# A change to a kernel

A Trainium2 kernel in Tile. Each change is traced through the code before it is run; then its result is given, and at the end why.

## The inputs

From the reference program:

~~~python
D_MODEL = 2048
BATCH = 1
SEQ = 512
DEPTH = 1
D_MIX = D_MODEL
N_MIXERS = 4
MIX_W = D_MIX // N_MIXERS
IN_COLS = 6 * MIX_W
S5_GROUP_CH = 16
S5_GROUPS = MIX_W // S5_GROUP_CH
S5_STATE = 64
CONV_WIDTH = 31
LRU_HEADS = 8
LRU_HEAD_DIM = MIX_W // LRU_HEADS
LRU_CONV_WIDTH = 4
LRU_C = 8.0
POOL_WINDOWS = (2, 4, 8, 16)
POOL_GROUP_W = MIX_W // len(POOL_WINDOWS)
FFN_DIM = 5504
FFN_CONV_WIDTH = 3
EPS = 1e-6
kernel_name = "hybrid_parallel_s5_conformer_rglru_pool"
_first_inputs = setup_inputs
_narrow_inputs = setup_inputs
~~~

The reference program's inputs, by name, type and shape:

~~~text
x: float32 [1, 512, 2048]
norm_mix_g: float32 [1, 2048]
w_in: float32 [1, 2048, 3072]
s5_lam_re: float32 [1, 32, 64]
s5_lam_im: float32 [1, 32, 64]
s5_log_step: float32 [1, 32]
s5_b_re: float32 [1, 32, 64, 16]
s5_b_im: float32 [1, 32, 64, 16]
s5_c_re: float32 [1, 32, 16, 64]
s5_c_im: float32 [1, 32, 16, 64]
s5_d: float32 [1, 512]
s5_w_glu: float32 [1, 512, 512]
s5_b_glu: float32 [1, 512]
cv_w_dw: float32 [1, 31, 512]
cv_b_dw: float32 [1, 512]
cv_ln_g: float32 [1, 512]
cv_ln_b: float32 [1, 512]
cv_w_pw: float32 [1, 512, 512]
cv_b_pw: float32 [1, 512]
lru_w_conv: float32 [1, 4, 512]
lru_b_conv: float32 [1, 512]
lru_w_r: float32 [1, 8, 64, 64]
lru_b_r: float32 [1, 512]
lru_w_i: float32 [1, 8, 64, 64]
lru_b_i: float32 [1, 512]
lru_lam: float32 [1, 512]
pool_w: float32 [1, 4, 128, 128]
pool_scale: float32 [1, 512]
w_out: float32 [1, 2048, 2048]
norm_ffn_g: float32 [1, 2048]
ffn_w_up: float32 [1, 2048, 11008]
ffn_w_dw: float32 [1, 3, 5504]
ffn_b_dw: float32 [1, 5504]
ffn_w_down: float32 [1, 5504, 2048]
norm_final_g: float32 [2048]
~~~

## The kernel

This version passes the check below.

~~~python
import numpy as np
import concourse.bacc as _bacc
import concourse.bass as bass
import concourse.tile as tile
from concourse import mybir
from concourse.bass_utils import run_bass_kernel_spmd as _run
F32 = mybir.dt.float32
F32R = mybir.dt.float32r
I32 = mybir.dt.int32
AF = mybir.ActivationFunctionType
ALU = mybir.AluOpType
ADD, SUB, MUL = ALU.add, ALU.subtract, ALU.mult
P = 128
D = 2048
S = 512
KT = D // P
MW = 512
FFN = 5504
NF = FFN // P
EPS = 1e-6
CW = 31
PACK = [
    ("g_ffn", 16), ("g_fin", 16), ("mask", 2),
    ("s5_d", 4), ("s5_b_glu", 4), ("cv_w", 4 * CW), ("cv_b", 4), ("ln_g", 4), ("ln_b", 4),
    ("b_pw", 4), ("lru_w", 16), ("lru_b", 4), ("lru_br", 4), ("lru_bi", 4), ("lru_lam", 4),
    ("pool_s", 4), ("f_w", 3 * NF), ("f_b", NF), ("rc", 16), ("eye", 128),
]
OFF = {}
_o = 0
for _n, _w in PACK:
    OFF[_n] = (_o, _w)
    _o += _w
NPACK = _o
NS = 272
MAGIC = 12582912.0
HALF1 = 22
class Kernel:
    def __init__(self, tc, a, out):
        self.tc, self.nc, self.a, self.out = tc, tc.nc, a, out
        self.gens = []
    def prm(self, name, i=0, n=1):
        o, _ = OFF[name]
        return self.par[:, o + i:o + i + n]
    def tt(self, out, x, y, op, eng=None):
        (eng or self.nc.vector).tensor_tensor(out, x, y, op=op)
    def stt(self, out, x, s, y, op0, op1):
        self.nc.vector.scalar_tensor_tensor(out, x, s, y, op0=op0, op1=op1)
    def ts(self, out, x, s0, s1, op0, op1=None, eng=None):
        eng = eng or self.nc.vector
        if op1 is None:
            eng.tensor_scalar(out, x, s0, None, op0=op0)
        else:
            eng.tensor_scalar(out, x, s0, s1, op0=op0, op1=op1)
    def act(self, out, x, f, scale=1.0, bias=0.0):
        self.nc.scalar.activation(out, x, f, scale=scale, bias=bias)
    def tmp(self, tag, w=512, dt=F32, pool=None):
        self.nt += 1
        return (pool or self.tp).tile([P, w], dt, tag=tag, name=f"{tag}_{self.nt}")
    def at(self, i, dt=F32R):
        self.nt += 1
        return self.ap.tile([P, S], dt, tag=f"A{i}", name=f"A{i}_{self.nt}")
    def mt(self, i, dt=F32):
        self.nt += 1
        return self.mp.tile([P, S], dt, tag=f"M{i}", name=f"M{i}_{self.nt}")
    def pa(self, w=512):
        self.nt += 1
        return self.psA.tile([P, w], F32, tag="a", name=f"pa{self.nt}")
    def pb(self, w=512):
        self.nt += 1
        return self.psB.tile([P, w], F32, tag="b", name=f"pb{self.nt}")
    def mm(self, ps, l, r, start, stop):
        self.nc.tensor.matmul(ps, lhsT=l, rhs=r, start=start, stop=stop)
    def mm3(self, ps, lh, ll, rh, rl, start, stop):
        self.mm(ps, lh, rh, start, False)
        self.mm(ps, lh, rl, False, False)
        self.mm(ps, ll, rh, False, stop)
    def split_to(self, hi, lo, src, scale=None):
        if scale is None:
            self.nc.scalar.copy(hi, src)
            self.tt(lo, src, hi.bitcast(F32), SUB)
        else:
            self.act(hi, src, AF.Copy, scale=scale)
            self.stt(lo, src, scale, hi.bitcast(F32), MUL, SUB)
    def split(self, src, tag):
        hi, lo = self.tmp(tag + "h", dt=F32R), self.tmp(tag + "l", dt=F32R)
        self.split_to(hi, lo, src)
        return hi, lo
    def plan(self, srcs):
        self.srcs, self.staged, self.used = srcs, {}, 0
    def stage_upto(self, n):
        n = min(n, len(self.srcs))
        while len(self.staged) < n:
            i = len(self.staged)
            with self.tc.high_priority(self.hp):
                raw = self.wp.tile([P, 1024], F32, tag="raw", name=f"raw{i}")
                src = self.srcs[i]
                dst = raw if src.ndim == 2 else raw.rearrange("p (k c)->p k c", k=src.shape[1])
                hi = self.wp.tile([P, 1024], F32R, tag="hi", name=f"hi{i}")
                lo = self.wp.tile([P, 1024], F32R, tag="lo", name=f"lo{i}")
                if i == 0:
                    for k in range(2):
                        c = slice(512 * k, 512 * k + 512)
                        self.nc.sync.dma_start(raw[:, c], src[:, k])
                        self.split_to(hi[:, c], lo[:, c], raw[:, c])
                else:
                    self.nc.sync.dma_start(dst, src)
                    self.split_to(hi, lo, raw)
            self.staged[i] = (hi, lo)
    def chunk(self):
        self.stage_upto(self.used + 2)
        c = self.staged[self.used]
        self.used += 1
        return c
    def add(self, gen, weight):
        self.gens.append((gen, weight))
    def pump(self, budget):
        idle = 0
        while budget > 0 and self.gens and idle < len(self.gens):
            g, w = self.gens.pop(0)
            self.gens.append((g, w))
            try:
                for n in range(w):
                    cost = next(g)
                    if cost is None:
                        idle += 1
                        break
                    idle = 0
                    budget -= cost
            except StopIteration:
                self.gens.pop()
                idle = 0
    def finish(self, gen):
        self.gens = [(g, w) for g, w in self.gens if g is not gen]
        for _ in gen:
            pass
    def rstd_bc(self, acc, n, dst):
        nc = self.nc
        ps = self.pb()
        for t in range(4):
            self.mm(ps[:, t:t + 1], acc[:, t * P:(t + 1) * P], self.ones[:, 0:1], True, True)
        r = self.tmp("tiny", 16, pool=self.cp)
        v, s, y, w = r[:, 0:4], r[:, 4:8], r[:, 8:12], r[:, 12:16]
        self.ts(v, ps[:, 0:4], 1.0 / n, EPS, MUL, ADD)
        self.act(s, v, AF.Sqrt)
        nc.vector.reciprocal(y, s)
        self.tt(w, y, y, MUL)
        self.tt(w, w, v, MUL)
        self.ts(w, w, -0.5, 1.5, MUL, ADD)
        self.tt(y, y, w, MUL)
        ps2 = self.pb()
        for t in range(4):
            self.mm(ps2[:, t * P:(t + 1) * P], y[:, t:t + 1].broadcast_to([P, P]), self.prm("eye", 0, 128), True, True)
        nc.scalar.copy(dst, ps2)
    def exp_acc(self, out, x, k, r, t, d, ki):
        self.ts(k, x, 1.4426950408889634, MAGIC, MUL, ADD)
        yield 400
        self.ts(k, k, MAGIC, None, SUB)
        self.stt(r, k, -0.693359375, x, MUL, ADD)
        yield 800
        self.stt(r, k, 2.12194440e-4, r, MUL, ADD)
        self.act(t, r, AF.Tanh, scale=0.5)
        self.ts(d, t, -1.0, 1.0, MUL, ADD)
        yield 800
        self.nc.vector.reciprocal(d, d)
        yield 1900
        self.stt(out, t, 1.0, d, ADD, MUL)
        self.ts(k, k, 127.0, 0.0, ADD, ALU.max)
        yield 800
        self.ts(k, k, 255.0, 8388608.0, ALU.min, MUL)
        self.nc.vector.tensor_copy(ki, k)
        yield 800
        self.tt(out, out, ki.bitcast(F32), MUL)
        yield 400
    def s5_prep(self):
        nc, a = self.nc, self.a
        V = nc.vector
        with self.tc.tile_pool(name="prep", bufs=1) as pp:
            cnt = [0]
            def T(w=NS, dt=F32):
                cnt[0] += 1
                return pp.tile([P, w], dt, name=f"pr{cnt[0]}")
            self.BB = [self.mt(12 + e).rearrange("p (r c)->p r c", r=2) for e in range(2)]
            self.CC = [self.mt(14 + e).rearrange("p (r c)->p r c", r=2) for e in range(2)]
            lam = pp.tile([P, 3, NS], F32, name="lamp")
            nc.sync.dma_start(lam, a["s5_lam"])
            bch = pp.tile([P, 2, 256], F32, name="bch")
            nc.sync.dma_start(bch, a["s5_bch"])
            bst = pp.tile([P, 2, 256], F32, name="bst")
            nc.sync.dma_start(bst, a["s5_bst"])
            cst = pp.tile([P, 2, 256], F32, name="cst")
            nc.sync.dma_start(cst, a["s5_cst"])
            lr, li, ls = lam[:, 0], lam[:, 1], lam[:, 2]
            k, r, t, d, st = T(), T(), T(), T(), T()
            ki = T(dt=I32)
            yield from self.exp_acc(st, ls, k, r, t, d, ki)
            ar, th = T(), T()
            self.tt(ar, lr, st, MUL)
            self.tt(th, li, st, MUL)
            yield 1200
            self.ts(k, th, 0.15915494309189535, MAGIC, MUL, ADD)
            self.ts(k, k, MAGIC, None, SUB)
            yield 800
            self.stt(th, k, -6.28125, th, MUL, ADD)
            self.stt(th, k, -1.9350051879882812e-3, th, MUL, ADD)
            yield 800
            self.stt(th, k, -3.0199159819e-7, th, MUL, ADD)
            self.ts(th, th, -3.1415925, 3.1415925, ALU.max, ALU.min)
            yield 800
            sn, sh = T(), T()
            self.act(sn, th, AF.Sin)
            self.act(sh, th, AF.Sin, scale=0.5)
            em, ea, q2 = T(), T(), T()
            self.act(t, ar, AF.Tanh, scale=0.5)
            self.ts(d, t, -1.0, 1.0, MUL, ADD)
            yield 400
            V.reciprocal(d, d)
            yield 1900
            self.stt(em, t, 2.0, d, MUL, MUL)
            self.ts(ea, em, 1.0, None, ADD)
            yield 800
            self.stt(q2, sh, 2.0, sh, MUL, MUL)
            cb = T()
            self.ts(cb, q2, -1.0, 1.0, MUL, ADD)
            yield 800
            br, bi, zr = T(), T(), T()
            self.tt(br, ea, cb, MUL)
            self.tt(bi, ea, sn, MUL)
            yield 800
            self.tt(zr, em, cb, MUL)
            self.tt(zr, zr, q2, SUB)
            yield 800
            den, cr, ci, w = T(), T(), T(), T()
            self.tt(den, lr, lr, MUL)
            self.tt(w, li, li, MUL)
            self.tt(den, den, w, ADD)
            yield 1200
            V.reciprocal(den, den)
            yield 1900
            self.tt(cr, zr, lr, MUL)
            self.tt(w, bi, li, MUL)
            self.tt(cr, cr, w, ADD)
            yield 1200
            self.tt(cr, cr, den, MUL)
            self.tt(ci, bi, lr, MUL)
            self.tt(w, zr, li, MUL)
            yield 1200
            self.tt(ci, ci, w, SUB)
            self.tt(ci, ci, den, MUL)
            yield 800
            pr, pi = br[:, 0:16], bi[:, 0:16]
            w1, w2 = T(16), T(16)
            for lev in range(8):
                nr, nni, ni = self.PW[:, lev, 0], self.PW[:, lev, 1], self.PW[:, lev, 2]
                self.tt(w1, pr, pr, MUL)
                self.tt(w2, pi, pi, MUL)
                self.tt(nr, w1, w2, SUB)
                self.stt(ni, pr, 2.0, pi, MUL, MUL)
                self.stt(nni, pr, -2.0, pi, MUL, MUL)
                pr, pi = nr, ni
                yield 600
            def cmul(o_r, o_i, xr, xi, yr, yi, wa):
                self.tt(o_r, xr, yr, MUL, nc.gpsimd)
                self.tt(wa, xi, yi, MUL, nc.gpsimd)
                self.tt(o_r, o_r, wa, SUB, nc.gpsimd)
                self.tt(o_i, xr, yi, MUL, nc.gpsimd)
                self.tt(wa, xi, yr, MUL, nc.gpsimd)
                self.tt(o_i, o_i, wa, ADD, nc.gpsimd)
            wa = T(256)
            BB = self.BB
            cmul(BB[1][:, 0], BB[1][:, 1], cr[:, 16:NS], ci[:, 16:NS], bch[:, 0], bch[:, 1], wa)
            yield 10
            cmul(BB[0][:, 0], BB[0][:, 1], br[:, 16:NS], bi[:, 16:NS], BB[1][:, 0], BB[1][:, 1], wa)
            yield 10
            v3 = lambda x: x.rearrange("p (j h)->p j h", h=16)
            bc = lambda x: x[:, 0:16].unsqueeze(2).broadcast_to([P, 16, 16])
            wb = v3(T(256))
            br2, bi2 = v3(T(256)), v3(T(256))
            cmul(br2, bi2, bc(cr), bc(ci), v3(bst[:, 0]), v3(bst[:, 1]), wb)
            yield 10
            CC = self.CC
            cl, cl2 = v3(CC[0][:, 1]), v3(CC[1][:, 1])
            cmul(v3(CC[0][:, 0]), cl, bc(br), bc(bi), v3(cst[:, 0]), v3(cst[:, 1]), wb)
            cmul(v3(CC[1][:, 0]), cl2, bc(br), bc(bi), v3(CC[0][:, 0]), cl, wb)
            nc.scalar.mul(cl, cl, -1.0)
            nc.scalar.mul(cl2, cl2, -1.0)
            yield 10
            b32 = pp.tile([P, 2, 16, 32], F32, name="b32")
            c32 = pp.tile([P, 2, 2, 16, 32], F32, name="c32")
            nc.gpsimd.memset(b32, 0.0)
            nc.gpsimd.memset(c32, 0.0)
            for gp in range(2):
                h, c = slice(64 * gp, 64 * gp + 64), slice(16 * gp, 16 * gp + 16)
                nc.scalar.copy(b32[h, 0, :, c], br2[h])
                nc.scalar.copy(b32[h, 1, :, c], bi2[h])
                nc.scalar.copy(c32[h, 0, 0, :, c], v3(cst[:, 0])[h])
                nc.scalar.mul(c32[h, 0, 1, :, c], v3(cst[:, 1])[h], -1.0)
                nc.scalar.copy(c32[h, 1, 0, :, c], v3(CC[0][:, 0])[h])
                nc.scalar.copy(c32[h, 1, 1, :, c], cl[h])
            ps = self.pb()
            for m in range(2):
                for j in range(16):
                    q, jj = divmod(j, 4)
                    o = ps[32 * jj:32 * jj + 32, 128 * m + 32 * q:128 * m + 32 * q + 32]
                    self.mm(o, b32[:, 0, j], c32[:, m, 0, j], True, False)
                    self.mm(o, b32[:, 1, j], c32[:, m, 1, j], False, True)
            yield 10
            for jj in range(4):
                rows = slice(32 * jj, 32 * jj + 32)
                for m, t, o in ((0, 0, 0), (1, 0, 64), (0, 1, 64)):
                    c0 = o + 32 * (jj % 2)
                    src = ps[rows, 128 * m:128 * m + 128].rearrange("p (q c)->p q c", q=4)
                    dh, dl = (x[rows, :, t, c0:c0 + 32] for x in (self.Dh, self.Dl))
                    nc.scalar.copy(dh, src)
                    self.tt(dl, src, dh.bitcast(F32), SUB)
                yield 600
    def s5_main(self):
        nc = self.nc
        sp = self.s5p
        for q in range(4):
            u = self.mixed[q]
            uh = sp.tile([P, 2, 256], F32R, tag="uh", name=f"uh{q}")
            ul = sp.tile([P, 2, 256], F32R, tag="ul", name=f"ul{q}")
            u3 = u.rearrange("p (t i)->p t i", t=2)
            nc.scalar.copy(uh, u3)
            self.tt(ul, u3, uh.bitcast(F32), SUB)
            yield 600
            bh = sp.tile([P, 2, 2, 2, 64], F32R, tag="bh", name=f"bh{q}")
            bl = sp.tile([P, 2, 2, 2, 64], F32R, tag="bl", name=f"bl{q}")
            for e in range(2):
                for gp in range(2):
                    m = self.prm("mask", gp)
                    self.ts(bh[:, e, :, gp], self.BB[e][:, :, 64 * q:64 * q + 64], m, None, MUL)
                    self.stt(bl[:, e, :, gp], self.BB[e][:, :, 64 * q:64 * q + 64], m, bh[:, e, :, gp].bitcast(F32), MUL, SUB)
                yield 800
            X = sp.tile([P, 4, 2, 257], F32, tag="X", name=f"X{q}")
            nc.gpsimd.memset(X[:, :, :, 0:1], 0.0)
            for jj in range(4):
                rows = slice(32 * jj, 32 * jj + 32)
                ps = self.pb().rearrange("p (r i)->p r i", r=2)
                for ri in range(2):
                    for e in range(2):
                        l_h, l_l = bh[rows, e, ri], bl[rows, e, ri]
                        self.mm3(ps[:, ri], l_h, l_l, uh[rows, e], ul[rows, e], e == 0, e == 1)
                nc.scalar.copy(X[:, jj, :, 1:257], ps)
                yield 10
            for lev, dd, up in [(l, 1 << l, True) for l in range(8)] + [(l, 1 << l, False) for l in range(6, -1, -1)]:
                if up:
                    tgt, srcs = slice(2 * dd, 257, 2 * dd), slice(dd, 257 - dd, 2 * dd)
                    n = 128 // dd
                else:
                    tgt, srcs = slice(3 * dd, 257, 2 * dd), slice(2 * dd, 257 - dd, 2 * dd)
                    n = 128 // dd - 1
                if n >= 100:
                    for jj in range(4):
                        j = 4 * q + jj
                        Tg, Y = X[:, jj, :, tgt], X[:, jj, :, srcs]
                        w = lambda c: self.PW[:, lev, c, j:j + 1]
                        self.stt(Tg, Y, w(0), Tg, MUL, ADD)
                        self.stt(Tg[:, 0], Y[:, 1], w(1), Tg[:, 0], MUL, ADD)
                        self.stt(Tg[:, 1], Y[:, 0], w(2), Tg[:, 1], MUL, ADD)
                        yield 950
                else:
                    Tg, Y = X[:, :, :, tgt], X[:, :, :, srcs]
                    js = slice(4 * q, 4 * q + 4)
                    l1 = self.PW[:, lev, 0, js].unsqueeze(2).unsqueeze(3).broadcast_to([P, 4, 2, n])
                    l2 = self.PW[:, lev, 1:3, js].rearrange("p t j->p j t").unsqueeze(3).broadcast_to([P, 4, 2, n])
                    w1 = self.tmp("bk1")[:, 0:8 * n].rearrange("p (j t n)->p j t n", j=4, t=2)
                    w2 = self.tmp("bk2")[:, 0:8 * n].rearrange("p (j t n)->p j t n", j=4, t=2)
                    self.tt(w1, Y, l1, MUL)
                    self.tt(w2, Y[:, :, ::-1, :], l2, MUL)
                    self.tt(Tg, Tg, w1, ADD)
                    self.tt(Tg, Tg, w2, ADD)
                    yield 4 * (100 + 8.3 * n)
            cp = self.Cpad
            for e in range(2):
                for gp in range(2):
                    hs = slice(64 * gp, 64 * gp + 64)
                    for par in range(2):
                        c0 = 64 * e + 32 * par + 16 * gp
                        s = self.CC[e][hs].rearrange("p r (q w t h)->p r q w t h", q=4, w=2, t=2)[:, :, q, :, par, :]
                        dh = cp[hs, 0].rearrange("p r (w t) c->p r w t c", t=2)[:, :, :, par, c0:c0 + 16]
                        dl = cp[hs, 1].rearrange("p r (w t) c->p r w t c", t=2)[:, :, :, par, c0:c0 + 16]
                        nc.gpsimd.tensor_copy(dh, s)
                        self.tt(dl, s, dh.bitcast(F32), SUB, nc.gpsimd)
            yield 10
            yq = self.tmp("bk1")
            for pair in range(2):
                ps = self.pb(256)
                r64 = slice(64 * pair, 64 * pair + 64)
                for t in range(2):
                    self.mm3(ps, self.Dh[r64, q, t], self.Dl[r64, q, t], uh[r64, t], ul[r64, t], t == 0, False)
                for par in range(2):
                    jj = 2 * pair + par
                    xh = sp.tile([P, 2, 256], F32R, tag="xh", name=f"xh{q}_{jj}")
                    xl = sp.tile([P, 2, 256], F32R, tag="xl", name=f"xl{q}_{jj}")
                    nc.scalar.copy(xh, X[:, jj, :, 0:256])
                    self.tt(xl, X[:, jj, :, 0:256], xh.bitcast(F32), SUB)
                    yield 610
                    for ri in range(2):
                        self.mm3(ps, cp[:, 0, ri, jj], cp[:, 1, ri, jj], xh[:, ri], xl[:, ri], False, par == 1 and ri == 1)
                yp = sp.tile([P, 256], F32, tag="yp", name=f"yp{q}_{pair}")
                nc.scalar.copy(yp, ps)
                for e in range(2):
                    nc.gpsimd.dma_start(yq[r64, 256 * e:256 * e + 256], yp[64 * e:64 * e + 64])
                yield 10
            y = self.tmp("bk2")
            self.stt(y.rearrange("p (i t)->p t i", t=2), u3, self.prm("s5_d", q), yq.rearrange("p (t i)->p t i", t=2), MUL, ADD)
            yield 663
            self.act(u, y, AF.Gelu_apprx_tanh)
            yield 10
        self.s5_done = True
    def square(self, ins):
        ps = [self.pb() for _ in range(4)]
        for k in range(4):
            if k % 2 == 0:
                wh, wl = self.chunk()
            xh, xl = ins(k)
            for o in range(4):
                c = slice((k % 2) * 512 + o * P, (k % 2) * 512 + o * P + P)
                self.mm3(ps[o], wh[:, c], wl[:, c], xh, xl, k == 0, k == 3)
        return ps
    def cv_in(self, c, pv, pg):
        hv, gg = self.tmp("cva"), self.tmp("cva")
        self.stt(hv, pv, 0.5, self.rstd, MUL, MUL)
        self.tt(gg, pg, self.rstd, MUL)
        self.act(gg, gg, AF.Tanh, scale=0.5)
        h = self.tmp("h")
        self.stt(h, gg, 1.0, hv, ADD, MUL)
        return (h,)
    def dwconv(self, acc, x, taps, name, c, bias):
        w = lambda d: self.prm(name, c * taps + taps - 1 - d)
        self.act(acc, x, AF.Identity, scale=w(0), bias=self.prm(bias, c))
        yield 10
        for d in range(1, taps):
            self.stt(acc[:, d:], x[:, 0:S - d], w(d), acc[:, d:], MUL, ADD)
            yield 663
    def cv_conv(self, c, h):
        acc = self.mt(4 + c)
        self.mixed[4 + c] = acc
        yield from self.dwconv(acc, h, CW, "cv_w", c, "cv_b")
    def cv_norm(self):
        nc = self.nc
        accs = self.mixed[4:8]
        s1 = self.tmp("cvb")
        self.tt(s1, accs[0], accs[1], ADD)
        for c in (2, 3):
            self.tt(s1, s1, accs[c], ADD)
            yield 600
        mu = self.pb()
        self.mm(mu, self.inv, s1, True, True)
        for c in range(4):
            self.tt(accs[c], accs[c], mu, SUB)
            yield 600
        s2 = self.tmp("cvb")
        nc.scalar.square(s2, accs[0])
        for c in range(1, 4):
            sq = self.tmp("cvc")
            nc.scalar.square(sq, accs[c])
            self.tt(s2, s2, sq, ADD)
            yield 600
        rs = self.tmp("cvb")
        self.rstd_bc(s2, MW, rs)
        yield 1000
        for c in range(4):
            t = self.tmp("cvc")
            self.tt(accs[c], accs[c], rs, MUL)
            g, b = self.half[:, 4 + c:5 + c], self.half[:, 8 + c:9 + c]
            self.act(t, accs[c], AF.Tanh, scale=g, bias=b)
            self.act(accs[c], accs[c], AF.Identity, scale=g, bias=b)
            self.stt(accs[c], t, 1.0, accs[c], ADD, MUL)
            yield 1200
    def lru_in(self, c, px, pg):
        x, g = self.tmp("h"), self.mt(8 + c)
        self.tt(x, px, self.rstd, MUL)
        self.tt(g, pg, self.rstd, MUL)
        self.act(g, g, AF.Gelu_apprx_tanh)
        self.mixed[8 + c] = g
        return (x,)
    def lru(self, c, x):
        nc = self.nc
        raw = self.tmp("swr", 256)
        nc.gpsimd.dma_start(raw[:, 0:P], self.a["lru_wr"][:, c])
        nc.gpsimd.dma_start(raw[:, P:], self.a["lru_wi"][:, c])
        wh, wl = self.tmp("swh", 256, F32R), self.tmp("swl", 256, F32R)
        self.split_to(wh, wl, raw)
        yield 300
        xc = self.tmp("l_x")
        yield from self.dwconv(xc, x, 4, "lru_w", c, "lru_b")
        xh, xl = self.split(xc, "lx")
        yield 600
        pr, pi = self.pb(), self.pb()
        self.mm3(pr, wh[:, 0:P], wl[:, 0:P], xh, xl, True, True)
        self.mm3(pi, wh[:, P:], wl[:, P:], xh, xl, True, True)
        r, i, a, z = (self.tmp(t) for t in ("l_r", "l_i", "l_a", "l_z"))
        self.act(r, pr, AF.Tanh, scale=0.5, bias=self.half[:, 12 + c:13 + c])
        self.act(i, pi, AF.Tanh, scale=0.5, bias=self.half[:, 16 + c:17 + c])
        yield 10
        lm, lp2 = self.lc[:, c:c + 1], self.lc[:, 4 + c:5 + c]
        self.act(a, r, AF.Exp, scale=lm, bias=lm)
        self.act(r, r, AF.Tanh, scale=lp2, bias=lp2)
        yield 10
        for _ in range(2):
            self.stt(z, a, 1.0, r, ADD, MUL)
            self.ts(a, z, -1.0, 1.0, MUL, ADD)
            yield 900
        self.act(r, r, AF.Sqrt)
        self.stt(xc, i, 1.0, xc, ADD, MUL)
        yield 600
        self.stt(r, a, 1.0, r, ADD, MUL)
        yield 600
        self.stt(xc, xc, 0.5, r, MUL, MUL)
        yield 600
        nc.vector.tensor_tensor_scan(z, a, xc, 0.0, op0=MUL, op1=ADD)
        yield 600
        g = self.mixed[8 + c]
        self.tt(g, z, g, MUL)
        yield 600
    def pool_in(self, c, px):
        x = self.tmp("h")
        self.tt(x, px, self.rstd, MUL)
        return (x,)
    def pool(self, c, x):
        nc = self.nc
        win = 2 << c
        cur = x
        for l in range(c + 1):
            d = 1 << l
            nx = self.tmp("l_z" if l % 2 else "l_a")
            nc.scalar.copy(nx[:, 0:d], cur[:, 0:d])
            self.tt(nx[:, d:], cur[:, d:], cur[:, 0:S - d], ADD)
            cur = nx
            yield 600
        h = win - 1
        self.tt(cur[:, 0:h], cur[:, 0:h], self.prm("rc", 0, h), MUL)
        self.tt(x[:, 0:h], cur[:, 0:h], x[:, 0:h], SUB)
        self.stt(x[:, h:], cur[:, h:], 1.0 / win, x[:, h:], MUL, SUB)
        self.mixed[12 + c] = x
        yield 800
    def pool_out(self, c, hi, lo):
        raw = self.tmp("swr", 256)
        self.nc.gpsimd.dma_start(raw[:, 0:P], self.a["pool_w"][c])
        wh, wl = self.tmp("swh", 256, F32R), self.tmp("swl", 256, F32R)
        self.split_to(wh[:, 0:P], wl[:, 0:P], raw[:, 0:P])
        xh, xl = self.split(self.mixed[12 + c], "lx")
        ps = self.pb()
        self.mm3(ps, wh[:, 0:P], wl[:, 0:P], xh, xl, True, True)
        self.split_to(hi, lo, ps, self.prm("pool_s", c))
    def consts(self):
        nc, h = self.nc, self.half
        self.ts(h[:, 0:4], self.prm("s5_b_glu", 0, 4), 0.5, None, MUL)
        self.ts(h[:, 4:8], self.prm("ln_g", 0, 4), 0.5, None, MUL)
        self.ts(h[:, 8:12], self.prm("ln_b", 0, 4), 0.5, None, MUL)
        self.ts(h[:, 12:16], self.prm("lru_br", 0, 4), 0.5, None, MUL)
        self.ts(h[:, 16:20], self.prm("lru_bi", 0, 4), 0.5, None, MUL)
        yield 500
        lam = self.prm("lru_lam", 0, 4)
        z = self.tmp("lsc", 48, pool=self.cp)
        v = [z[:, 4 * n:4 * n + 4] for n in range(12)]
        zi = self.tmp("lsi", 4, dt=I32, pool=self.cp)
        x, e, k, r, t, d, s, s2, p, m = v[:10]
        self.ts(m, lam, -1.0, 0.0, MUL, ALU.max)
        self.ts(x, lam, -1.0, None, MUL)
        self.tt(x, x, lam, ALU.min)
        yield 300
        yield from self.exp_acc(e, x, k, r, t, d, zi)
        self.ts(d, e, 2.0, None, ADD)
        nc.vector.reciprocal(d, d)
        self.tt(s, e, d, MUL)
        self.tt(s2, s, s, MUL)
        self.ts(p, s2, 1.0 / 17, 1.0 / 15, MUL, ADD)
        yield 600
        for c in (13, 11, 9, 7, 5, 3, 1):
            self.tt(p, p, s2, MUL)
            self.ts(p, p, 1.0 / c, None, ADD)
            yield 300
        self.tt(p, p, s, MUL)
        self.stt(m, p, 2.0, m, MUL, ADD)
        self.ts(self.lc[:, 0:4], m, -4.0, None, MUL)
        self.ts(self.lc[:, 4:8], m, 2.0, None, MUL)
        yield 500
    def main(self):
        tc, nc, a = self.tc, self.nc, self.a
        self.nt = 0
        self.hp = 2000
        self.bud = 4000
        self.s5_done = False
        with (
            tc.manual_schedule(engines={mybir.EngineType.SP}),
            tc.tile_pool(name="cp", bufs=1) as cp,
            tc.tile_pool(name="ap", bufs=1) as ap,
            tc.tile_pool(name="mp", bufs=1) as mp,
            tc.tile_pool(name="wp", bufs=2) as wp,
            tc.tile_pool(name="psA", bufs=4, space=bass.MemoryType.PSUM) as psA,
            tc.tile_pool(name="psB", bufs=4, space=bass.MemoryType.PSUM) as psB,
        ):
            self.cp, self.ap, self.mp, self.wp, self.psA, self.psB = cp, ap, mp, wp, psA, psB
            srcs = [a["w_a"][:, 2 * i:2 * i + 2] for i in range(8)]
            order = [t for c in range(4) for t in (c, 4 + c)]
            order += [t for c in range(4) for t in (8 + c, 12 + c)]
            order += [16 + c for c in range(4)]
            for t in order:
                srcs += [a["w_b"][t][:, 8 * h:8 * h + 8] for h in range(2)]
            wo = a["w_out"]
            gr1, gr2 = (8, 10, 12, 14), (4, 6, 0, 2)
            for q in range(4):
                srcs += [wo[:, k:k + 2, 512 * q:512 * q + 512] for k in gr1]
            srcs += [a[n][:, 2 * i:2 * i + 2] for n in ("cv_pw", "s5_glu") for i in range(2)]
            for q in range(4):
                srcs += [wo[:, k:k + 2, 512 * q:512 * q + 512] for k in gr2]
            halves = ((0, HALF1), (HALF1, NF))
            for f0, f1 in halves:
                for f in range(f0, f1):
                    for t in (f, NF + f):
                        srcs += [a["w_up"][t][:, 8 * h:8 * h + 8] for h in range(2)]
                for sw in range(2):
                    srcs += [a["w_down"][f * P:f * P + P, 1024 * sw:1024 * sw + 1024] for f in range(f0, f1)]
            self.plan(srcs)
            self.par = cp.tile([P, NPACK], F32, name="par")
            self.ones = cp.tile([P, 1], F32, name="ones")
            nc.vector.memset(self.ones, 1.0)
            self.inv = cp.tile([P, P], F32, name="inv")
            nc.vector.memset(self.inv, 1.0 / MW)
            self.half = cp.tile([P, 20], F32, name="half")
            self.lc = cp.tile([P, 8], F32, name="lc")
            self.rstd = cp.tile([P, S], F32, name="rstd")
            self.mixed = [None] * 16
            with tc.tile_pool(name="s5k", bufs=1) as s5k:
                self.PW = s5k.tile([P, 8, 3, 16], F32, name="PW")
                self.Dh = s5k.tile([P, 4, 2, P], F32R, name="Dh")
                self.Dl = s5k.tile([P, 4, 2, P], F32R, name="Dl")
                nc.gpsimd.memset(self.Dh.bitcast(F32), 0.0)
                nc.gpsimd.memset(self.Dl.bitcast(F32), 0.0)
                self.mixers(s5k)
            self.tail()
    def xload(self, kt):
        nc = self.nc
        with self.tc.high_priority(self.hp):
            x = self.mt(kt)
            nc.sync.dma_start(x, self.a["xT"][:, kt])
            self.hh[kt], self.hl[kt] = self.at(kt), self.at(16 + kt)
            self.split_to(self.hh[kt], self.hl[kt], x, self.gmix[:, kt:kt + 1])
            if kt == 0:
                nc.scalar.square(self.acc, x)
            else:
                q = self.tmp("sq")
                nc.scalar.square(q, x)
                self.tt(self.acc, self.acc, q, ADD, nc.gpsimd)
    def proj_tile(self, budget):
        ps = self.pa()
        for h in range(2):
            wh, wl = self.chunk()
            for k in range(8):
                kt = 8 * h + k
                c = slice(k * P, k * P + P)
                self.mm3(ps, wh[:, c], wl[:, c], self.hh[kt], self.hl[kt], kt == 0, kt == 15)
            if h == 0:
                self.pump(budget)
        return ps
    def mixers(self, s5k):
        tc, nc = self.tc, self.nc
        self.hh, self.hl = [None] * 16, [None] * 16
        with tc.tile_pool(name="tp0", bufs=2) as tp0:
            self.tp = tp0
            self.gmix = tp0.tile([P, 16], F32, name="gmix")
            nc.sync.dma_start(self.gmix, self.a["g_mix"])
            self.acc = self.tmp("acc")
            ps = [self.pa() for _ in range(4)]
            self.stage_upto(1)
            for kt in (0, 1):
                self.xload(kt)
            prep = None
            for i in range(8):
                if i < 7:
                    self.stage_upto(i + 2)
                    for kt in range(4 * i + 2, min(4 * i + 6, 16)):
                        self.xload(kt)
                if i == 3:
                    nc.sync.dma_start(self.par, self.a["par"])
                    prep = self.s5_prep()
                    self.add(prep, 1)
                wh, wl = self.chunk()
                for k, o in [(k, o) for k in range(2) for o in range(4)] if i < 7 else [(k, o) for o in range(4) for k in range(2)]:
                    kt = 2 * i + k
                    c = slice(k * S + o * P, k * S + o * P + P)
                    self.mm3(ps[o], wh[:, c], wl[:, c], self.hh[kt], self.hl[kt], kt == 0, kt == 15)
                if i == 6:
                    self.rstd_bc(self.acc, D, self.rstd)
                self.pump(3500)
            for q in range(4):
                u = self.mt(q)
                self.mixed[q] = u
                v = lambda x: x.rearrange("p (i t)->p t i", t=2)
                self.tt(u.rearrange("p (t i)->p t i", t=2), v(ps[q]), v(self.rstd), MUL)
            self.finish(prep)
        with (
            tc.tile_pool(name="tp", bufs=1) as tp,
            tc.tile_pool(name="tp2", bufs=2) as tp2,
            tc.tile_pool(name="tp4", bufs=4) as tp4,
            tc.tile_pool(name="s5p", bufs=1) as s5p,
        ):
            self.tp, self.s5p = tp, s5p
            many = {"cva": tp2, "cvb": tp2, "cvc": tp2, "h": tp4}
            base_tmp = self.tmp
            self.tmp = lambda tag, w=512, dt=F32, pool=None: base_tmp(tag, w, dt, pool or many.get(tag))
            self.Cpad = s5p.tile([P, 2, 2, 4, P], F32R, name="Cpad")
            nc.gpsimd.memset(self.Cpad.bitcast(F32), 0.0)
            s5, cv, lp = self.s5_main(), self.chain(0), self.chain(1)
            self.add(lp, 3)
            self.add(cv, 3)
            self.add(s5, 2)
            self.add(self.consts(), 1)
            self.inbox, self.done = [[], []], [0, 0]
            for n in range(12):
                c = n % 4
                fin, run = ((self.cv_in, self.cv_conv), (self.lru_in, self.lru), (self.pool_in, self.pool))[n // 4]
                ps = [self.proj_tile(self.bud) for _ in range(2 if n < 8 else 1)]
                self.until(n - 3)
                self.inbox[n >= 4].append((run, (c,) + fin(c, *ps)))
            self.until(12)
            self.out_proj(s5, cv)
            self.tmp = base_tmp
    def until(self, n):
        while self.done[0] < min(n, 4) or self.done[1] < n - 4:
            self.pump(500)
    def chain(self, i):
        while self.done[i] < (4, 8)[i]:
            if self.done[i] >= len(self.inbox[i]):
                yield None
                continue
            f, args = self.inbox[i][self.done[i]]
            yield from f(*args)
            self.done[i] += 1
        if i == 0:
            yield from self.cv_norm()
    def out_proj(self, s5, cv):
        tc, nc, a = self.tc, self.nc, self.a
        mh, ml = [None] * 16, [None] * 16
        for c in range(4):
            mh[8 + c], ml[8 + c] = self.at(c), self.at(4 + c)
            self.split_to(mh[8 + c], ml[8 + c], self.mixed[8 + c])
        self.x2 = [self.at(16 + d, F32) for d in range(16)]
        for d in range(16):
            nc.gpsimd.dma_start(self.x2[d], a["xT"][:, d])
        for c in range(4):
            mh[12 + c], ml[12 + c] = self.at(8 + c), self.at(12 + c)
            self.pool_out(c, mh[12 + c], ml[12 + c])
        def quad(q, order, budget):
            ps = [self.pa() for _ in range(4)]
            for n, k0 in enumerate(order):
                wh, wl = self.chunk()
                for k, o in [(k, o) for k in range(2) for o in range(4)] if n < 3 else [(k, o) for o in range(4) for k in range(2)]:
                    c = slice(k * S + o * P, k * S + o * P + P)
                    self.mm3(ps[o], wh[:, c], wl[:, c], mh[k0 + k], ml[k0 + k], n == 0 and k == 0, n == 3 and k == 1)
                self.pump(budget)
            return ps
        for q in range(4):
            ps = quad(q, (8, 10, 12, 14), self.bud)
            for o in range(4):
                self.tt(self.x2[4 * q + o], self.x2[4 * q + o], ps[o], ADD)
        self.finish(cv)
        def sin(base):
            def f(k):
                h, l = self.tmp("l_r" if k % 2 else "l_a", dt=F32R), self.tmp("l_i" if k % 2 else "l_z", dt=F32R)
                self.split_to(h, l, self.mixed[base + k])
                return h, l
            return f
        ps = self.square(sin(4))
        for c in range(4):
            self.act(self.mixed[4 + c], ps[c], AF.Identity, bias=self.prm("b_pw", c))
        self.finish(s5)
        ps = self.square(sin(0))
        for o in range(4):
            t = self.tmp("cva")
            self.act(t, ps[o], AF.Tanh, scale=0.5, bias=self.half[:, o:o + 1])
            self.stt(self.mixed[o], t, 1.0, self.mixed[o], ADD, MUL)
        for n, k in enumerate((4, 5, 6, 7, 0, 1, 2, 3)):
            mh[k], ml[k] = self.at(2 * n), self.at(2 * n + 1)
            self.split_to(mh[k], ml[k], self.mixed[k], 0.5 if k < 4 else None)
        self.quad = quad
    def tail(self):
        tc, nc, a = self.tc, self.nc, self.a
        self.gens = []
        with tc.tile_pool(name="bp", bufs=1) as bp, tc.tile_pool(name="fp", bufs=2) as fp:
            self.tp = fp
            h2, l2 = [], []
            acc = fp.tile([P, S], F32, tag="acc", name="acc2")
            for q in range(4):
                ps = self.quad(q, (4, 6, 0, 2), 0)
                for o in range(4):
                    d = 4 * q + o
                    x = self.x2[d]
                    self.tt(x, x, ps[o], ADD)
                    h2.append(bp.tile([P, S], F32R, name=f"h2_{d}"))
                    l2.append(bp.tile([P, S], F32R, name=f"l2_{d}"))
                    self.split_to(h2[d], l2[d], x, self.prm("g_ffn", d))
                    self.sumsq(acc, x, d == 0)
            rstd = self.cp.tile([P, S], F32, name="rstd2")
            self.rstd_bc(acc, D, rstd)
            acc = fp.tile([P, S], F32, tag="acc", name="acc3")
            for f0, f1 in ((0, HALF1), (HALF1, NF)):
                acts = []
                for f in range(f0, f1):
                    pp = []
                    for t in range(2):
                        ps = self.pa() if t == 0 else self.pb()
                        pp.append(ps)
                        for h in range(2):
                            wh, wl = self.chunk()
                            for k in range(8):
                                kt = 8 * h + k
                                c = slice(k * P, k * P + P)
                                self.mm3(ps, wh[:, c], wl[:, c], h2[kt], l2[kt], kt == 0, kt == 15)
                    n = f - f0
                    act = self.at(n, F32) if n < 16 else self.mt(n - 16)
                    g, c = self.mt(6 + f % 2), self.mt(8 + f % 2)
                    self.tt(g, pp[0], rstd, MUL)
                    self.act(c, g, AF.Identity, scale=self.prm("f_w", 3 * f + 2), bias=self.prm("f_b", f))
                    for d in (1, 2):
                        self.stt(c[:, d:], g[:, 0:S - d], self.prm("f_w", 3 * f + 2 - d), c[:, d:], MUL, ADD)
                    self.act(c, c, AF.Gelu_apprx_tanh)
                    self.tt(act, pp[1], rstd, MUL)
                    self.tt(act, act, c, MUL)
                    acts.append(act)
                for sw in range(2):
                    ps = [self.pa() if d < 4 else self.pb() for d in range(8)]
                    for n, f in enumerate(range(f0, f1)):
                        wh, wl = self.chunk()
                        ah, al = self.mt(10 + n % 3, F32R), self.mt(13 + n % 3, F32R)
                        self.split_to(ah, al, acts[n])
                        for d in range(8):
                            c = slice(d * P, d * P + P)
                            self.mm3(ps[d], wh[:, c], wl[:, c], ah, al, n == 0, f == f1 - 1)
                    for d in range(8):
                        x = self.x2[8 * sw + d]
                        self.tt(x, x, ps[d], ADD)
                        if f1 == NF:
                            self.sumsq(acc, x, sw == 0 and d == 0)
            self.rstd_bc(acc, D, rstd)
            for d in range(16):
                x = self.x2[d]
                self.stt(x, x, self.prm("g_fin", d), rstd, MUL, MUL)
                nc.sync.dma_start(self.out[:, d], x)
    def sumsq(self, acc, x, first):
        if first:
            self.nc.scalar.square(acc, x)
        else:
            q = self.tmp("sq")
            self.nc.scalar.square(q, x)
            self.tt(acc, acc, q, ADD)
def kernel(x, norm_mix_g, w_in, s5_lam_re, s5_lam_im, s5_log_step, s5_b_re, s5_b_im,
           s5_c_re, s5_c_im, s5_d, s5_w_glu, s5_b_glu, cv_w_dw, cv_b_dw, cv_ln_g, cv_ln_b,
           cv_w_pw, cv_b_pw, lru_w_conv, lru_b_conv, lru_w_r, lru_b_r, lru_w_i, lru_b_i,
           lru_lam, pool_w, pool_scale, w_out, norm_ffn_g, ffn_w_up, ffn_w_dw, ffn_b_dw,
           ffn_w_down, norm_final_g):
    f = lambda v: np.asarray(v)
    C = np.ascontiguousarray
    col = lambda v: f(v).reshape(-1, P).T
    taps = lambda v: f(v).reshape(f(v).shape[0], -1, P).transpose(2, 1, 0).reshape(P, -1)
    ch = np.arange(P)
    vals = {
        "g_ffn": col(norm_ffn_g[0]), "g_fin": col(norm_final_g),
        "mask": np.stack([(ch // 16) % 2 == 0, (ch // 16) % 2 == 1], 1),
        "s5_d": col(s5_d[0]), "s5_b_glu": col(s5_b_glu[0]), "cv_w": taps(cv_w_dw[0]), "cv_b": col(cv_b_dw[0]),
        "ln_g": col(cv_ln_g[0]), "ln_b": col(cv_ln_b[0]), "b_pw": col(cv_b_pw[0]),
        "lru_w": taps(lru_w_conv[0]), "lru_b": col(lru_b_conv[0]), "lru_br": col(lru_b_r[0]),
        "lru_bi": col(lru_b_i[0]), "lru_lam": col(lru_lam[0]), "pool_s": col(pool_scale[0]),
        "f_w": taps(ffn_w_dw[0]), "f_b": col(ffn_b_dw[0]),
        "rc": np.broadcast_to(1.0 / (np.arange(16) + 1.0), (P, 16)), "eye": np.eye(P),
    }
    par = C(np.concatenate([vals[n].astype(np.float32) for n, _ in PACK], 1))
    kt = lambda w: f(w).reshape(-1, P, f(w).shape[-1]).transpose(1, 0, 2)
    st = lambda v: f(v).reshape(16, P).T
    chl = lambda v: np.repeat(f(v).reshape(4, 8, 1, 64), 16, 2).reshape(4, P, 64).transpose(1, 0, 2).reshape(P, 256)
    ls = np.broadcast_to(f(s5_log_step[0])[:, None], (32, 64))
    s5_lam = C(np.stack([np.concatenate([st(v), chl(v)], 1) for v in (s5_lam_re[0], s5_lam_im[0], ls)], 1))
    bch = lambda v: f(v).reshape(4, 8, 64, 16).transpose(1, 3, 0, 2).reshape(P, 256)
    bst = lambda v: f(v).reshape(16, P, 16).transpose(1, 0, 2).reshape(P, 256)
    cst = lambda v: f(v).transpose(0, 2, 1).reshape(16, P, 16).transpose(1, 0, 2).reshape(P, 256)
    two = lambda g, x0, x1: C(np.stack([g(x0[0]), g(x1[0])], 1))
    def diag(w):
        o = np.zeros((P, 4, P), np.float32)
        for h in range(8):
            r = slice(64 * (h % 2), 64 * (h % 2) + 64)
            o[r, h // 2, r] = f(w)[h]
        return o
    tiles = lambda w: C(f(w).reshape(KT, P, -1, P).transpose(2, 1, 0, 3))
    ins = {
        "par": par, "g_mix": C(col(norm_mix_g[0])), "xT": C(kt(f(x)[0].T)), "w_a": C(kt(f(w_in)[0, :, :MW])), "w_b": tiles(f(w_in)[0, :, MW:]),
        "s5_lam": s5_lam, "s5_bch": two(bch, s5_b_re, s5_b_im), "s5_bst": two(bst, s5_b_re, s5_b_im),
        "s5_cst": two(cst, s5_c_re, s5_c_im), "s5_glu": C(kt(s5_w_glu[0])), "cv_pw": C(kt(cv_w_pw[0])),
        "lru_wr": diag(lru_w_r[0]), "lru_wi": diag(lru_w_i[0]), "pool_w": C(f(pool_w)[0]),
        "w_out": C(kt(w_out[0])), "w_up": tiles(ffn_w_up[0]), "w_down": C(f(ffn_w_down)[0]),
    }
    nc = _bacc.Bacc("TRN2", target_bir_lowering=False, num_devices=1)
    aps = {n: nc.dram_tensor(n, v.shape, F32, kind="ExternalInput").ap() for n, v in ins.items()}
    out = nc.dram_tensor("out", (P, KT, S), F32, kind="ExternalOutput").ap()
    with tile.TileContext(nc) as tc:
        Kernel(tc, aps, out).main()
    r = _run(nc, [ins], core_ids=[0])
    y = np.asarray(r.results[0]["out"])
    return C(y.transpose(1, 0, 2).reshape(D, S).T).reshape(1, S, D)
~~~

## The check

Each version is built for the chip and then run in the instruction-level simulator with its race detector on. The run must end, and the outputs must be finite and agree with the reference within bounds. A version can fail by a data race, a semaphore race, a deadlock, NaN or inf, wrong values, a read of memory that it has not written, or a refusal by the build. The simulator fills memory that was never written with NaN and refuses most reads of bytes that still belong to an earlier tile. Tile gives a tile its slot at its first write; tiles of one tag take their slots in the order in which the code first writes them, while other ready work may be reordered; a deadlock over slots is found when the kernel is built.

## Change 1, to the kernel above

~~~diff
--- before.py
+++ after.py
@@ -674,7 +674,7 @@
                     self.stage_upto(i + 2)
                     for kt in range(4 * i + 2, min(4 * i + 6, 16)):
                         self.xload(kt)
-                if i == 3:
+                if i == 2:
                     nc.sync.dma_start(self.par, self.a["par"])
                     prep = self.s5_prep()
                     self.add(prep, 1)
@@ -683,14 +683,16 @@
                     kt = 2 * i + k
                     c = slice(k * S + o * P, k * S + o * P + P)
                     self.mm3(ps[o], wh[:, c], wl[:, c], self.hh[kt], self.hl[kt], kt == 0, kt == 15)
-                if i == 6:
-                    self.rstd_bc(self.acc, D, self.rstd)
+                if i == 5:
+                    with tc.high_priority(self.hp):
+                        self.rstd_bc(self.acc, D, self.rstd)
                 self.pump(3500)
             for q in range(4):
                 u = self.mt(q)
                 self.mixed[q] = u
                 v = lambda x: x.rearrange("p (i t)->p t i", t=2)
                 self.tt(u.rearrange("p (t i)->p t i", t=2), v(ps[q]), v(self.rstd), MUL)
+            first = self.proj_tile(self.bud)
             self.finish(prep)
         with (
             tc.tile_pool(name="tp", bufs=1) as tp,
@@ -713,7 +715,8 @@
             for n in range(12):
                 c = n % 4
                 fin, run = ((self.cv_in, self.cv_conv), (self.lru_in, self.lru), (self.pool_in, self.pool))[n // 4]
-                ps = [self.proj_tile(self.bud) for _ in range(2 if n < 8 else 1)]
+                ps = [first] if n == 0 else []
+                ps += [self.proj_tile(self.bud) for _ in range((2 if n < 8 else 1) - len(ps))]
                 self.until(n - 3)
                 self.inbox[n >= 4].append((run, (c,) + fin(c, *ps)))
             self.until(12)
~~~

### Trace

1. The hunks, in order.
 - `if i == 2:` moves the `par` DMA and the creation of `s5_prep` one trip earlier; it touches `par`, pool `prep`, and tags M12 to M15.
 - `rstd_bc` moves from trip 6 to trip 5 under `high_priority`; it touches tag "b" in PSUM, `tiny`, `acc`, `rstd` and `eye`.
 - `first = self.proj_tile(self.bud)` before `self.finish(prep)` takes a tag "a" bank, two weight chunks and a `pump(4000)` while the only generator is `prep`.
 - `ps = [first] if n == 0` leaves n = 0 a single `proj_tile`, so one pump fewer after `add(self.consts(), 1)`.

2. Does early `prep` collide with x tiles 14 and 15? The loads are kt 0-1, then 2-5, 6-9, 10-13 at i = 2, and 14-15 at i = 3. The `mt(14 + e)` calls now precede `xload(14)`. At i = 2 the pump spends 400+800+800+1900 and stops inside `exp_acc`. `CC` is first written after about 26000 of cost, so x14 and x15 are written first and take their slots first. This closes.

3. Is `acc` complete at i = 5? Its last add is kt = 15, at i = 3. `eye` arrives with `par` at i = 2. Prep's `pb()` write comes past 26000, which trips 2 to 5 do not reach, so the order of tag "b" is unchanged. This closes.

4. Can `first` obtain a bank? Tag "a" has four slots, all held by `ps[0..3]`; their readers, the `self.tt(u...` lines, are issued before `proj_tile`. Chunks remain in plan order 8, 9, 10... Nothing waits in a circle.

5. The lost pump: `lru` reads `lm, lp2 = self.lc[:, c:c + 1]...`, and only `consts` writes `lc`. Is the write still traced before the read? The yields of `consts` are 500, 300, then 400, 800, 800, 1900, 800, 800, 400, then 600, seven of 300, and 500. `lc` is written on the 18th `next`. Call the count C. Weights are lp 3, cv 3, s5 2, consts 1.

6. New code by hand.
 - n = 0, one pump (cv and lp idle): s5 1400, C1, s5 810, C2, s5 20, C3, s5 960; budget -390.
 - n = 1: C4, cv 1336, s5 1900; then C5, cv 1989, s5 950+2525.
 - n = 2: C6, cv, s5 1462+931; then C7, cv, s5 1198 (12 left), C8.
 - n = 3: cv, s5 900, C9, cv; then s5 933, C10, cv, s5 1530.
 - n = 4: C11, cv, s5 3921; then C12, cv, s5 1900. cv has made 27 yields of the 31 in its first conv.
 - `until(1)`: C13, cv to 30; s5 1900; C14, cv ends conv 0. lru 0 now enters the inbox.

7. n = 5, order s5, consts, lp, cv. First pump: s5 620, C15, lp 300+10+663, cv 1989, s5 620. Second: C16, lp 663+663+600, cv 1989. Then `until(2)`: conv 1 has made only 8 yields, so it pumps. The first `pump(500)` runs s5 1220. The second runs C17 for 300, leaving 200, so lp gets its three steps: 10 (the `r`, `i` tanh), 10, 900. The second of these issues `self.act(a, r, AF.Exp, scale=lm, bias=lm)`. C18 has not run, so `lc` has no write in the program before this read.

8. Does the old code keep the order? With its second n = 0 pump, C4 and C5 occur before cv starts. n = 1 reaches C8, n = 2 C10, n = 3 C12, n = 4 C15, and `until(1)` C16. At n = 5 the first pump gives C17 and lp 973; the second gives C18 before lp continues. The old margin is thin but holds, so the removed pump is what reverses the order.

9. Could the scheduler repair this? Tile orders accesses by the order in which they are traced; a read traced before any write has no producer to wait on. `lc` is a cp tile with no memset, and its later write would be ordered after the read. The half-biases are written at C1 and are safe.

10. Weighing: prep, PSUM and `rstd` changes close. The fault is certain, since the order is fixed in Python: `lc` column 0 and column 4 are read by ScalarE before `consts` writes them. The forecast is a read of never-written memory; NaN would be its consequence, and a refusal at build over the unallocated tile is the lesser alternative.

Verdict before the run: it reads memory that it has not written, or goes out of bounds (chance of passing: 4 in 100).

### Result

The version read memory that it had not written, or went out of bounds.

~~~text
RuntimeError: Attempt to read data for sbuf tensor lc_81 (id: 10) accessed memory that's uninitialized
~~~

## Trying a fix

Steps 5 to 7 of the trace found this fault. Tile `lc` (printed as `lc_81`, id 10) is read by the `AF.Exp` line of `lru` at n = 5, while `consts` has made 17 steps and its writes to `lc` need the 18th. The repair completes `consts` before any `lru` enters the inbox.

~~~diff
--- before.py
+++ after.py
@@ -711,5 +711,6 @@
             self.add(cv, 3)
             self.add(s5, 2)
-            self.add(self.consts(), 1)
+            cst = self.consts()
+            self.add(cst, 1)
             self.inbox, self.done = [[], []], [0, 0]
             for n in range(12):
@@ -719,4 +720,6 @@
                 ps += [self.proj_tile(self.bud) for _ in range((2 if n < 8 else 1) - len(ps))]
                 self.until(n - 3)
+                if n == 4:
+                    self.finish(cst)
                 self.inbox[n >= 4].append((run, (c,) + fin(c, *ps)))
             self.until(12)
~~~

At n = 4, `finish` runs every step of `consts` after C14, so both writes to `lc` are traced before `lru` exists in the inbox, whatever the pump budgets do. The early `prep`, early `rstd_bc` and `first` stay. No tile or PSUM bank is added, since `consts` uses only `cp` tiles. The remaining risk is a second fault later in the changed interleaving, perhaps over tag "b"; it looks small because each generator keeps its own order. Chance of passing: 88 in 100.

The patched version passed the check.

The run confirms that completing `consts` at n = 4 removes the uninitialized read and that no second fault shows; the patched version was not run on a chip. The patch cures the fault. It gives up the interleaving of the remaining `consts` steps with the other generators. The moves of `prep`, `rstd_bc` and `first` passed together, so no run proves one of them alone.

## Why change 1 failed

The deciding rule is that a read traced before any write has no producer to wait on. The message shows it: the build accepted the early read and the simulator stopped at it. Before the change nothing in the Python code forced `consts` ahead of `lru` either; only the extra `pump` at n = 0 put the 18th turn ahead of the Exp. A chip would be harmed too (not run): by the code nothing writes that tile before the read, so leftover SBUF bytes would become scale and bias.

The trace in hindsight. Step 7 decided it, resting on the 18 turns of step 5 and the trips of step 6. Recounting gives the same: turn 17 is the last 300, 200 of budget remains, and `lru` yields 10, 10, 900. Step 8's counts for the old code (C8, C10, C12, C15, C16, then C17 and C18 at n = 5) also hold. The message settles the doubt of step 9: no producer was inserted for the early read. The patched version keeps the moves of steps 2, 3 and 4, so its run supports their closing in the simulator.

To carry over. When a change alters the turns that a budgeted pump gives its generators, by moving, adding or removing a pump call or by changing a cost, a weight or a budget, recount the turns: check that the write of each tile that one generator fills is still traced before another generator's first read of it, unless a `finish` forces that order.
